# A change to a kernel

A Trainium2 kernel in Tile. Each change is traced through the code before it is run; then its result is given, and at the end why.

## The inputs

From the reference program:

~~~python
D_MODEL = 1024
BATCH = 1
SEQ = 256
DEPTH = 2
N_EVEN = (DEPTH + 1) // 2
N_ODD = DEPTH // 2
N_Q_HEADS = 8
N_KV_HEADS = 2
HEAD_DIM = 64
Q_GROUP = N_Q_HEADS // N_KV_HEADS
WINDOW = 128
ATTN_BLOCK = 128
ALIBI_MAX = 8.0
CONV_WIDTH_B = D_MODEL // 2
CONV_GROUPS_B = 8
CONV_K_B = 3
Q_DIM = N_Q_HEADS * HEAD_DIM
KV_DIM = N_KV_HEADS * HEAD_DIM
EVEN_IN = Q_DIM + 2 * KV_DIM + 3 * CONV_WIDTH_B
EVEN_MIX = Q_DIM + CONV_WIDTH_B
EVEN_SPLITS = (Q_DIM, Q_DIM + KV_DIM, Q_DIM + 2 * KV_DIM, Q_DIM + 2 * KV_DIM + CONV_WIDTH_B, Q_DIM + 2 * KV_DIM + 2 * CONV_WIDTH_B)
LRU_WIDTH = D_MODEL
LRU_HEADS = 8
LRU_HEAD_DIM = LRU_WIDTH // LRU_HEADS
CONV_K_C = 4
LRU_C = 8.0
D_FF = (D_MODEL * 7) // 2
N_EXPERTS = 8
TOP_K = 2
MOE_BLOCK = 128
NORM_EPS = 1e-6
NEG_INF = -1e30
MIX_WIDTH = D_MODEL
FOX_HEADS = MIX_WIDTH // (4 * HEAD_DIM)
MOBA_HEADS = MIX_WIDTH // (4 * HEAD_DIM)
RWKV_HEADS = MIX_WIDTH // (2 * HEAD_DIM)
FOX_WIDTH = FOX_HEADS * HEAD_DIM
RWKV_DECAY_LORA = 64
def setup_inputs(seed=0):
    out = dict(first_inputs(seed))
    for name, value in second_inputs(seed + 1).items():
        if name != "x":
            out[name + "_2"] = value
    return out
def setup_inputs(seed=0):
    import zlib
    import numpy as np
    out = dict(_drawn_inputs(seed))
    spreads = {}
    factors = {'hy_q_gain': 6.197,
     'hy_k_gain': 3.004,
     'rg_gate_a_b': 6.388,
     'rg_gate_x_b': 8.0,
     'ffn1_norm_2': 4.118,
     'mix_norm_2': 2.913,
     'fox_q_gain_2': 8.0,
     'fox_k_gain_2': 8.0,
     'moba_q_gain_2': 8.0,
     'moba_k_gain_2': 8.0,
     'rwkv_k_k_2': 7.026,
     'rwkv_ln_w_2': 6.002,
     'rwkv_ln_b_2': 5.882,
     'xattn_norm_2': 8.0,
     'xattn_mem_norm_2': 8.0,
     'xattn_q_gain_2': 8.0,
     'xattn_k_gain_2': 8.0,
     'ffn2_norm_2': 5.72}
    for name, (base, spread) in spreads.items():
        noise = np.random.default_rng([zlib.crc32(name.encode()), seed]).standard_normal(out[name].shape)
        drawn = base * np.exp(spread * noise) if base else spread * noise
        out[name] = __import__('jax').numpy.asarray(drawn.astype(out[name].dtype))
    for name, factor in factors.items():
        out[name] = (out[name] * factor).astype(out[name].dtype)
    return out
~~~

## The kernel

This version passes the check below. Parts that the changes do not touch are left out, as marked.

~~~python
import math
from contextlib import ExitStack, contextmanager, nullcontext
import concourse.bass as bass
import concourse.tile as tile
from concourse import mybir
FT = mybir.dt.float32
FR = mybir.dt.float32r
I32 = mybir.dt.int32
AF = mybir.ActivationFunctionType
OP = mybir.AluOpType
AX = mybir.AxisListType
P = 128
S = 256
D = 1024
KT = D // P
SLOTS = {"":19,"f":11,"g":14}
FILL = ((2,2,3,1),(4,0,3,1),(4,0,3,1),(4,0,3,1),(4,0,3,1))
FILL0 = 0
RING = 6
AHEAD = 5
SPLIT = 1
WHI = 6
PFILL = (10,6,4,0)
SFILL = 1
XFILL = 3
LG = (4, 4, 4, 4)
LF = (0, 0, 1, 11)
EPS = 1e-6
NEG = -1e30
class Norm:
    def __init__(self, K, x, gcol, raw=False):
        self.K, self.gcol, self.raw = K, gcol, raw
        self.xv = x if callable(x) else lambda b, lo, hi: x[:, b, lo:hi]
        self.hT = []
        self.ss = K.work.tile([P, 2, 2], FT, name="ss", tag="ss", bufs=2)
    def half(self, half):
        K, nc, xv = self.K, self.K.nc, self.xv
        if half == 0 and not self.raw:
            hh, hl = (K.v2(K.ring.tile([P, 2048], FR, name=n, tag="ring")) for n in ("hTh", "hTl"))
            self.hT = [(hh[:, k, :], hl[:, k, :]) for k in range(KT)]
        for kk in range(2):
# ... lines 42 to 49 left out
            for j in range(2):
# ... lines 51 to 55 left out
                nc.scalar.activation(t[0], o, AF.Identity, scale=g)
                nc.vector.scalar_tensor_tensor(t[1], o, g, t[0].bitcast(FT), op0=OP.mult, op1=OP.subtract)
        sq = K.w4("sq")
        for b in range(2):
            nc.scalar.activation(sq, xv(b, half * 512, (half + 1) * 512), AF.Square, accum_out=self.ss[:, half, b:b + 1])
    def stats(self):
        K, nc = self.K, self.K.nc
        v = K.work.tile([P, 2], FT, name="nv", tag="nv", bufs=2)
        nc.vector.tensor_tensor(v, self.ss[:, 0], self.ss[:, 1], op=OP.add)
        nc.vector.tensor_scalar(v, v, 1.0 / D, EPS, op0=OP.mult, op1=OP.add)
        self.v = v
        self.r = K.work.tile([P, 2], FT, name="rstd", tag="rstd", bufs=4)
        K.rsqrt(self.r, v, 2)
    def rows(self):
        K, nc = self.K, self.K.nc
        pr = K.ps("pr", tag="acc")
        for b in range(2):
            nc.tensor.transpose(pr[:, b * P:(b + 1) * P], self.r[:, b:b + 1].to_broadcast([P, P]), K.ident)
        self.rbc = K.work.tile([P, S], FT, name="rbc", tag="rbc", bufs=2)
        nc.vector.tensor_copy(self.rbc, pr[:, :S])
    def start(self, loads):
        K = self.K
# ... lines 78 to 82 left out
        for half in range(2):
            for i, t in enumerate(loads):
                for j in range(t[0][0].shape[-1] // P):
                    for k in range(4 * half, 4 * half + 4):
                        K.mm3(p[i][:, j * S:(j + 1) * S], [u[:, j * P:(j + 1) * P] for u in t[k]], self.hT[k],
                              False, k == KT - 1 and (j + 1) * P == t[0][0].shape[-1])
                if half == 0 and i == 0:
                    self.half(1)
                    self.stats()
        self.rows()
        return p
class Kern:
    def __init__(self, ctx, tc, a):
        self.tc, self.nc, self.a = tc, tc.nc, a
        self.lane = ""
        self.kv, self.aside = {}, {}
        self.table, self.others = None, []
        pool = lambda n, b, **kw: ctx.enter_context(tc.tile_pool(name=n, bufs=b, **kw))
        self.consts = pool("consts", 1)
        self.ring = pool("ring", RING)
        self.whi = pool("whi", WHI)
        self.work = pool("work", 2)
        self.psum = pool("psum", 4, space=bass.MemoryType.PSUM)
    def ps(self, name, dtype=FT, tag="ps", shape=(P, 512)):
        tag = self.lane or tag
        return self.psum.tile(list(shape), dtype, name=name, tag=tag, bufs=2)
    @contextmanager
    def on(self, lane):
        self.lane, old = lane, self.lane
        yield
        self.lane = old
    def fill(self, lane, n=None):
        with self.on(lane):
            while self.aside.get(lane) and n != 0:
                if next(self.aside[lane], self) is self:
                    self.aside[lane] = None
                n = None if n is None else n - 1
    def act(self, out, in_, func, **kw):
        i = self.nc.scalar.activation(out, in_, func, **kw)
        if func in (AF.Exp, AF.Ln):
            if self.table:
                self.behind(i, self.table)
        else:
            self.others.append(i)
    def behind(self, i, before):
        self.tc.add_manual_dep(i.ins, before.ins.name, mybir.DependencyInfo(
            mybir.DependencyClass.NoSync, mybir.DependencyReason.DATA), reason="tables")
    def logs(self):
        self.table = self.nc.scalar.preload_act_table_set("natural_log_exp_and_others")
        for i in self.others:
            self.behind(self.table, i)
        self.others = []
    def wload(self, w, k0, nk, c0, nc_, pieces=1, between=None):
        return self.wsplit(self.wfetch(w, k0, nk, c0, nc_, pieces, between), nk, nc_)
    def wfetch(self, w, k0, nk, c0, nc_, pieces=1, between=None):
        nc = self.nc
        src = w[k0 * P:(k0 + nk) * P, c0:c0 + nc_].rearrange("(k p) c -> p k c", p=P)
        t = self.ring.tile([P, 2048], FT, name="wt", tag="ring")
        tv, q = t[:, :nk * nc_].rearrange("p (k c) -> p k c", c=nc_), nk // pieces
        for i in range(pieces):
            nc.sync.dma_start(tv[:, i * q:(i + 1) * q], src[:, i * q:(i + 1) * q])
            if between and i == 0:
                between()
        return t
    def wsplit(self, t, nk, nc_):
        nc = self.nc
        out = []
        step = max(1, 1024 // nc_)
        for k in range(0, nk, step):
            n = min(step, nk - k)
            h = self.whi.tile([P, 1024], FR, name="wh", tag="whi")
            lo = self.whi.tile([P, 1024], FR, name="wl", tag="wlo")
            m, s = slice(0, n * nc_), slice(k * nc_, (k + n) * nc_)
            nc.scalar.activation(h[:, m], t[:, s], AF.Copy)
            nc.vector.tensor_tensor(lo[:, m], t[:, s], h.bitcast(FT)[:, m], op=OP.subtract)
            out += [[u[:, i * nc_:(i + 1) * nc_] for u in (h, lo)] for i in range(n)]
        return out
    def mm3(self, out, l, r, first, last):
        nc = self.nc
        nc.tensor.matmul(out, l[0], r[0], start=first, stop=False)
        nc.tensor.matmul(out, l[0], r[1], start=False, stop=False)
        nc.tensor.matmul(out, l[1], r[0], start=False, stop=last)
    def setup(self):
        nc, c = self.nc, self.consts
        jp = c.tile([P, P], FT, name="jp")
        nc.gpsimd.iota(jp, pattern=[[1, P]], base=0, channel_multiplier=-1, allow_small_or_imprecise_dtypes=True)
        self.jp = jp
        self.ident = c.tile([P, P], FT, name="ident")
        nc.vector.tensor_scalar(self.ident, jp, 0.0, None, op0=OP.is_equal)
        self.ones = c.tile([P, P], FT, name="ones")
        nc.vector.memset(self.ones, 1.0)
        self.bones = c.tile([P, P], FT, name="bones")
# ... lines 175 to 177 left out
        self.zero = c.tile([1, P], FR, name="zero")
        nc.vector.tensor_scalar(self.zero, jp[0:1, 0:1].to_broadcast([1, P]), 0.0, None, op0=OP.mult)
        self.magic = c.tile([P, 16], I32, name="magic")
        nc.vector.memset(self.magic, 0x5F1FFFF9)
    def pack(self, name, specs, dma):
        nc = self.nc
        st = self.w4("rows", P)
        if any(ap.shape[1] % P and ap.shape[1] != 64 for _, ap in specs):
            nc.gpsimd.memset(st, 0.0)
        col = self.consts.tile([P, sum(len(keys) * -(-ap.shape[1] // P) for keys, ap in specs)], FT, name=name)
        r = 0
        out = {}
        for keys, ap in specs:
# ... lines 191 to 195 left out
            elif n % P == 0:
                dma.dma_start(st[r:r + m * k, :], ap.rearrange("m (k c) -> (m k) c", c=P))
            else:
                for i in range(m):
                    s = r + i * k
# ... lines 201 to 209 left out
    def first_columns(self):
        self.colN = self.pack("colN", [(["norm_mix0", "norm_mix1"], self.a["norm_mix"])], self.nc.sync)
    def block1_columns(self):
        a = self.a
        self.colA = self.pack("colA", [
            (["norm_ffn0", "norm_ffn1"], a["norm_ffn"]),
            ([f"hy_conv{k}" for k in range(3)], a["hy_conv_w"][0]),
            (["hy_q_gain"], a["hy_q_gain"]), (["hy_k_gain"], a["hy_k_gain"])], self.nc.sync)
    def block2_columns(self):
# ... lines 219 to 226 left out
        for key in ("w0", "a0", "k_k", "k_a", "r_k", "ln_w", "ln_b"):
            v = a[f"rwkv_{key}_2"]
            spec.append((two(key), v.rearrange("l h d -> l (h d)") if key == "r_k" else v))
        self.colC = self.pack("colC", spec, self.nc.gpsimd)
    def rsqrt(self, out, v, n, rep=1):
        nc = self.nc
        t = self.work.tile([P, 2, 8], FT, name="nwt", tag="nwt", bufs=4)
        g = self.work.tile([P, 8], I32, name="nwg", tag="nwg", bufs=4)
        nc.vector.tensor_scalar(g[:, :n], v.bitcast(I32), 1, None, op0=OP.arith_shift_right)
        nc.vector.tensor_tensor(g[:, :n], self.magic[:, :n], g[:, :n], op=OP.subtract)
        y = g[:, :n].bitcast(FT)
        for i, (a, b) in enumerate(((1.68191391, -0.703952253), (1.5, -0.5))):
            nc.vector.tensor_tensor(t[:, 0, :n], y, y, op=OP.mult)
            nc.vector.scalar_tensor_tensor(t[:, 0, :n], t[:, 0, :n], b, v, op0=OP.mult, op1=OP.mult)
            o, u = out if i else t[:, 1, :n], t[:, 0, :n]
            if i and rep > 1:
                u, y = (z[:, :, None].to_broadcast([P, n, rep]) for z in (u, y))
            nc.vector.scalar_tensor_tensor(o, u, a, y, op0=OP.add, op1=OP.mult)
            y = o
    def advance(self):
        self.cur = self.subs.pop(0) if self.subs else None
        return next(self.cur) if self.cur else None
    def go(self, x, subs, out):
        self.subs, self.out = subs, out
        n = self.advance()
        n.half(0)
        while self.cur:
            cur = self.cur
            for _ in cur:
                pass
            assert cur is not self.cur
    def store(self, x, h):
        o = self.out.rearrange("(b p) d -> p b d", p=P)
        self.nc.sync.dma_start(o[:, :, h * 512:(h + 1) * 512], x[:, :, h * 512:(h + 1) * 512])
    def out_acc(self):
        t = [self.ps("acc", tag=g) for g in ("f", "f", "g", "g")]
        return [[t[2 * h + b] for h in range(2)] for b in range(2)]
    def out_chunk(self, acc, lhs, w, first):
        for _ in self.out_chunky(acc, lhs, w, first):
            pass
    def out_chunky(self, acc, lhs, w, first):
        for i in range(len(lhs)):
            for b in range(2):
                for h in range(2):
                    self.mm3(acc[b][h], [t[:, b * P:(b + 1) * P] for t in lhs[i]],
                             [u[:, h * 512:(h + 1) * 512] for u in w[i]], first and i == 0, False)
                    yield
    def finish(self, x, acc, lhs, w, scale, first=False):
        nc = self.nc
        n = len(lhs)
        nxt = self.advance()
        def mm(h, b):
            for i in range(n):
                self.mm3(acc[b][h], [t[:, b * P:(b + 1) * P] for t in lhs[i]],
                         [u[:, h * 512:(h + 1) * 512] for u in w[i]], first and i == 0, i == n - 1)
        def add(h, b):
            xv = x[:, b, h * 512:(h + 1) * 512]
            nc.vector.scalar_tensor_tensor(xv, acc[b][h], scale if isinstance(scale, float) else scale[:, b:b + 1], xv,
                                           op0=OP.mult, op1=OP.add)
        for b in range(2):
# ... lines 287 to 289 left out
        if nxt:
            nxt.half(0)
        else:
            self.store(x, 0)
        mm(1, 1)
        for b in range(2):
            add(1, b)
        if not nxt:
            self.store(x, 1)
    def w4(self, name, n=512, dt=FT, bufs=None):
        assert n <= 512
        return self.work.tile([P, n], dt, name=name, tag="s" + self.lane, bufs=SLOTS[self.lane])
    def proj2(self, w, c0, hT, name, load=None, tag="ps"):
        t = load or self.wload(w, 0, KT, c0, 256)
        p = self.ps(name, tag=tag)
        for j in range(2):
            for k in range(KT):
                self.mm3(p[:, j * S:(j + 1) * S], [u[:, j * P:(j + 1) * P] for u in t[k]], hT[k], k == 0, k == KT - 1)
        return p
    def proj2y(self, w, c0, hT, name):
        t = self.wload(w, 0, KT, c0, 256)
        p = self.ps(name)
        for j in range(2):
            for k in range(KT):
                self.mm3(p[:, j * S:(j + 1) * S], [u[:, j * P:(j + 1) * P] for u in t[k]], hT[k], k == 0, k == KT - 1)
                if k % 2:
                    yield
        return p
    def bc2(self, r):
        return r[:, None, :].to_broadcast([P, 2, S])
    @staticmethod
    def v2(t):
        return t.rearrange("p (j s) -> p j s", s=S)
    def split2(self, src, hh, hl):
        self.nc.scalar.activation(hh, src, AF.Copy)
        self.nc.vector.tensor_tensor(hl, src, hh.bitcast(FT), op=OP.subtract)
    def headnorm(self, q, n, width):
        sq = self.w4("hn_sq")
        self.nc.scalar.activation(sq[:, :n * S], q, AF.Square)
        return self.head_rsqrt(sq, n, width, 1.0 / width, EPS)
    def token_rsqrt(self, sq, width, nv):
# ... lines 331 to 333 left out
        for i in range(2 * n):
            nc.tensor.matmul(p[:, i * h:(i + 1) * h], sq[i // 4][:, i % 4 * P:(i % 4 + 1) * P],
                             self.bones[:, 0:P:64] if h == 2 else self.ones[:, 0:1], start=True, stop=True)
        e = self.work.tile([P, 2], FT, name="hn_e", tag="hn_e", bufs=2)
        nc.vector.tensor_scalar(e, nv, EPS, None, op0=OP.mult)
        t = self.work.tile([P, 2 * n * h], FT, name="tn_t", tag="tn_t", bufs=2)
# ... lines 340 to 344 left out
    def head_rsqrt(self, v, n, width, scale, eps, op=OP.add):
# ... lines 346 to 348 left out
        for i in range(2 * n):
            nc.tensor.matmul(p[:, i * h:(i + 1) * h], v[:, i * P:(i + 1) * P],
                             self.bones[:, 0:P:64] if h == 2 else self.ones[:, 0:1], start=True, stop=True)
        t = self.work.tile([P, 8], FT, name="hn_t", tag="hn_t", bufs=4)
        nc.vector.tensor_scalar(t[:, :m], p[:, :m], scale, eps, op0=OP.mult, op1=op)
        if h == 1:
            self.rsqrt(t[:, :m], t[:, :m], m)
        else:
            self.rsqrt(v[:, :n * S].rearrange("p (m c) -> p m c", c=width), t[:, :m], m, width)
        for i in range(2 * n):
            l = t[:, i:i + 1].to_broadcast([P, P]) if h == 1 else v[:, i * P:(i + 1) * P]
            nc.tensor.transpose(p[:, i * P:(i + 1) * P], l, self.ident)
        return p[:, :n * S]
    def ffn(self, x, gcol, wg, g0, wu, u0, wd, F, scale, hooks={}):
        nc = self.nc
        n = Norm(self, x, gcol())
        load = lambda c: [self.wload(wg, 0, KT, g0 + c, 256), self.wload(wu, 0, KT, u0 + c, 256)]
        t = load(0)
        yield n
# ... lines 368 to 370 left out
        if scale != 1.0:
            rs = self.work.tile([P, 2], FT, name="rs", tag="rs", bufs=2)
            nc.vector.tensor_scalar(rs, r, scale, None, op0=OP.mult)
        acc = None
        prev = None
        for c in range(0, F, 256):
            if c:
                t = load(c)
                p = [self.proj2(None, 0, n.hT, "pg", t[i]) for i in range(2)]
            t1 = self.v2(self.w4("ft1"))
            nc.vector.tensor_tensor(t1, self.v2(p[0]), self.bc2(rbc), op=OP.mult)
            self.act(t1, t1, AF.Silu)
            hid = self.mul_split(p[1], t1.rearrange("p j s -> p (j s)"))
            if c // 256 in hooks:
                hooks[c // 256]()
            if prev is not None:
                acc = acc or self.out_acc()
                self.out_chunk(acc, prev, self.wload(wd, (c - 256) // P, 2, 0, D), c == 256)
            prev = [[u[:, j * S:(j + 1) * S] for u in hid] for j in range(2)]
        self.finish(x, acc, prev, self.wload(wd, (F - 256) // P, 2, 0, D), rs)
    def mul_split(self, a, b):
        nc = self.nc
        t = self.w4("ms")
        nc.vector.tensor_tensor(t, a, b, op=OP.mult)
        hh = self.w4("msh", dt=FR)
        hl = self.w4("msl", dt=FR)
        nc.scalar.activation(hh, t, AF.Copy)
        nc.vector.tensor_tensor(hl, t, hh.bitcast(FT), op=OP.subtract)
        return hh, hl
    def outproj(self, x, parts, scale):
        acc = self.out_acc()
        for i, (lhs, w) in enumerate(parts[:-1]):
            self.out_chunk(acc, lhs, w(), i == 0)
        self.finish(x, acc, parts[-1][0], parts[-1][1](), scale, len(parts) == 1)
    def attn4(self, *args, **kw):
        g = self.attn4y(*args, **kw)
        while True:
            try:
                next(g)
            except StopIteration as e:
                return e.value
    def attn4y(self, Q, K, V, bias, sink=None, extra=None, y=None):
        nc = self.nc
        y = y or (self.w4("ayh", dt=FR), self.w4("ayl", dt=FR))
        S_, P_ = [None] * 4, [None] * 4
        def scores(h):
# ... lines 417 to 426 left out
            sm = self.work.tile([P, 4, 2], FT, name="at_m", tag="at_m", bufs=4)
# ... lines 428 to 443 left out
        def transposed(h):
            pp = self.ps("pp", tag="acc")
            for i in range(3):
                nc.tensor.transpose(pp[:, i * P:(i + 1) * P], S_[h][:, i * P:(i + 1) * P], self.ident)
            P_[h] = self.w4("at_pt", 384)
            nc.scalar.activation(P_[h], pp[:, :384], AF.Copy)
        def values(t):
            yp = self.ps("yp", tag="acc")
            for b in range(2):
                for kb in range(b + 1):
                    for hh in range(2):
                        i = b + kb
                        nc.tensor.matmul(yp[hh * 64:hh * 64 + 64, b * P:(b + 1) * P], V(t, hh, kb),
                                         P_[2 * t + hh][:, i * P:(i + 1) * P], start=kb == 0, stop=kb == b)
            self.split2(yp[:, :S], *[u[:, t * S:(t + 1) * S] for u in y])
# ... lines 459 to 463 left out
    def tok_major(self, v, n, name):
        nc = self.nc
        out = self.w4(name, 2 * n * P)
        o = out.rearrange("p (b c) -> p b c", b=2)
        for b in range(2):
            p = self.ps("tm", tag="acc")
            for t in range(n):
                nc.tensor.transpose(p[:, t * P:(t + 1) * P], v[:, t * S + b * P:t * S + (b + 1) * P], self.ident)
            nc.scalar.activation(o[:, b], p[:, :n * P], AF.Copy)
        return o
    def hybrid(self, x, second):
# ... lines 475 to 480 left out
        C = self.colA
# ... lines 482 to 490 left out
        sinks = self.work.tile([P, 8], FT, name="sinks", tag="sinks", bufs=1)
        nc.gpsimd.dma_start(sinks, a["hy_sinks"][0:1].to_broadcast([P, 8]))
        gq = self.work.tile([P, 1], FT, name="gq", tag="gq", bufs=1)
# ... lines 494 to 508 left out
        def query(pr):
            q1 = qn[pr]
            nc.vector.tensor_tensor(self.v2(q1), self.v2(pq[pr]), self.bc2(rbc), op=OP.mult)
            rq = self.headnorm(q1, 2, 64)
            nc.vector.scalar_tensor_tensor(q1, q1, gq, rq, op0=OP.mult, op1=OP.mult)
        def attention(pr):
            def bias(s, sp, t, hh):
                h = 4 * pr + 2 * t + hh
                nc.vector.scalar_tensor_tensor(s, dn, 2.0 ** -(h + 1), sp, op0=OP.mult, op1=OP.add)
            return self.attn4y(lambda t: qn[pr][:, t * S:(t + 1) * S], lambda t: kd[:, pr * S:(pr + 1) * S],
                               lambda t, hh, b: vt[:, b, pr * 64:pr * 64 + 64], bias,
                               sink=lambda t, hh: sinks[:, 4 * pr + 2 * t + hh:4 * pr + 2 * t + hh + 1], y=ys[pr])
# ... lines 521 to 532 left out
        def attend(pr):
            out[pr] = yield from attention(pr)
        self.aside["g"], self.aside["f"] = attend(0), attend(1)
        def step(k=None):
            for lane in "gf":
                self.fill(lane, k)
# ... lines 539 to 564 left out
    def lru_setup(self):
# ... lines 566 to 571 left out
        c = self.consts.tile([P, 2, 8], FT, name="lruc")
        t = self.work.tile([P, 5, 8], FT, name="lrut", tag="lrut", bufs=1)
# ... lines 574 to 588 left out
    def lru(self, x):
# ... lines 590 to 596 left out
        TS = lambda j: slice(j * S, (j + 1) * S)
        Y = []
        def gates():
            for pr in range(4):
                p = yield from self.proj2y(w, pr * 256, hT, "py")
                Y.append(self.w4("lru_y"))
                nc.vector.tensor_tensor(self.v2(Y[pr]), self.v2(p), self.bc2(rbc), op=OP.mult)
        self.aside = {"f": self.memory(0) if "mem_2" in a else None, "g": gates()}
        G = [self.wload(a[f"rg_gate_{k}_w"][0].rearrange("h i j -> (h i) j"), 0, KT, 0, P) for k in "ax"]
        XC, RG, IG = [], [], []
# ... lines 607 to 630 left out
        TH = []
# ... lines 632 to 641 left out
        last = [nc.scalar.activation(th, th, AF.Sqrt, scale=-1.0) for th in TH][-1]
        for lane in "gf":
            self.fill(lane)
        parts = []
        for pr in range(4):
# ... lines 647 to 652 left out
            nc.vector.tensor_tensor_scan(XC[pr], aa, th, 0.0, op0=OP.mult, op1=OP.add)
            self.behind(nc.scalar.activation(Y[pr], Y[pr], AF.Gelu_apprx_tanh), last)
            y = self.mul_split(Y[pr], XC[pr])
            parts.append(([[u[:, TS(j)] for u in y] for j in range(2)], lambda pr=pr: self.wload(wo, 2 * pr, 2, 0, D)))
        self.outproj(x, parts, 1.0)
    NE = 8
    FE = 3584
    def moe_setup(self):
        nc, c = self.nc, self.consts
        self.iota = c.tile([P, P], FT, name="iota")
        nc.gpsimd.iota(self.iota, pattern=[[1, P]], base=0, channel_multiplier=0, allow_small_or_imprecise_dtypes=True)
        self.desc = c.tile([P, 2, 8], FT, name="desc")
        nc.gpsimd.iota(self.desc, pattern=[[0, 2], [-1, 8]], base=8, channel_multiplier=0,
                       allow_small_or_imprecise_dtypes=True)
        self.wr = c.tile([P, KT, self.NE], FT, name="wr")
        nc.gpsimd.dma_start(self.wr, self.a["moe_router"][0].rearrange("(k p) e -> p k e", p=P))
    def route(self, x, n):
# ... lines 670 to 673 left out
        small = lambda n, k=8: self.work.tile([P, 2, k], FT, name="r_" + n, tag="r_" + n, bufs=1)
# ... lines 675 to 694 left out
        e = small("e", 1)
        nc.vector.tensor_tensor(e, m[:, :, 1:2], m[:, :, 0:1], op=OP.subtract)
        nc.scalar.activation(e, e, AF.Exp)
        nc.vector.tensor_scalar(g[:, :, 1:2], e, 1.0, None, op0=OP.add)
        nc.vector.reciprocal(g[:, :, 0:1], g[:, :, 1:2])
        nc.vector.tensor_tensor(g[:, :, 1:2], e, g[:, :, 0:1], op=OP.mult)
        M, G = small("M"), small("G")
# ... lines 702 to 705 left out
        before = self.w4("before", P)
        nc.vector.tensor_scalar(before, self.jp, 0.0, None, op0=OP.is_gt)
# ... lines 708 to 713 left out
        most = self.work.tile([P, 1], FT, name="most", tag="most", bufs=1)
# ... lines 715 to 718 left out
        mi = self.work.tile([P, 1], I32, name="mosti", tag="mosti", bufs=1)
        nc.vector.tensor_copy(mi, most)
        self.G, self.rank, self.most = G, rk, mi
        xs = []
        for b in range(2):
            xs.append([])
            for h in range(2):
                hi = self.w4("xsh", dt=FR)
                nc.scalar.activation(hi, x[:, b, h * 512:(h + 1) * 512], AF.Identity, scale=r[:, b:b + 1])
                xs[b].append(hi)
        self.xs, self.xr = xs, r
    def lows(self, x):
        xs = []
        for b in range(2):
            xs.append([])
            for h in range(2):
                lo = self.w4("xsl", dt=FR)
                self.nc.vector.scalar_tensor_tensor(lo, x[:, b, h * 512:(h + 1) * 512], self.xr[:, b:b + 1],
                                                    self.xs[b][h].bitcast(FT), op0=OP.mult, op1=OP.subtract)
                xs[b].append((self.xs[b][h], lo))
        return xs
    def pair(self, e0, off, gcol, xs):
        nc = self.nc
        oh = []
        for b in range(2):
            o = self.w4("oneh", 256, dt=FR)
            for i in range(2):
                nc.vector.tensor_scalar(o[:, i * P:(i + 1) * P], self.iota, float(off),
# ... lines 747 to 750 left out
        for kk in range(KT // 2):
            p = self.ps("pxg", tag="f")
            for j in range(2):
                k = 2 * kk + j
                n = 0
                for b in range(2):
                    for part in range(2):
                        nc.tensor.matmul(p[:, j * S:(j + 1) * S], xs[b][k // 4][part][:, (k % 4) * P:(k % 4 + 1) * P],
                                         oh[b], start=n == 0, stop=n == 3)
                        n += 1
            hi, lo = self.w4("xgh", dt=FR), self.w4("xgl", dt=FR)
            for j in range(2):
                k = 2 * kk + j
                sl = slice(j * S, (j + 1) * S)
                nc.scalar.activation(hi[:, sl], p[:, sl], AF.Identity, scale=gcol[:, k:k + 1])
                nc.vector.scalar_tensor_tensor(lo[:, sl], p[:, sl], gcol[:, k:k + 1], hi.bitcast(FT)[:, sl],
                                               op0=OP.mult, op1=OP.subtract)
                xg.append((hi[:, sl], lo[:, sl]))
        p = self.ps("pot", tag="f")
        for i in range(2):
            for b in range(2):
                nc.tensor.transpose(p[:, (i * 2 + b) * P:(i * 2 + b + 1) * P], oh[b].bitcast(FT)[:, i * P:(i + 1) * P],
                                    self.ident)
        t = self.w4("onehT", dt=FR)
        nc.scalar.activation(t, p, AF.Copy)
        oT = [t[:, :256], t[:, 256:]]
        p = self.ps("pgs", tag="f")
# ... lines 778 to 781 left out
        gs = self.work.tile([P, 2], FT, name="gs", tag="gs", bufs=2)
        nc.vector.tensor_copy(gs, p[:, :2])
        return xg, gs, oT
    def expert(self, x, e, xg, gs, oT, end, ahead):
        nc, a = self.nc, self.a
        wg, wu, wd = (a[n][0, e] for n in ("moe_w_gate", "moe_w_up", "moe_w_down"))
        i = e % 2
        lhs = [[u[:, i * P:(i + 1) * P] for u in t] for t in xg]
        ya, prev = None, None
        for c in range(0, self.FE + 512, 512):
            if c < self.FE:
                pg, pu = self.ps("pg"), self.ps("pu")
                for q, w in ((pg, wg), (pu, wu)):
                    for kh in range(2):
                        t = ahead.pop(0) if ahead else self.wfetch(w, 4 * kh, 4, c, 512)
                        t = t if isinstance(t, list) else self.wsplit(t, 4, 512)
                        for k in range(4):
                            self.mm3(q, lhs[4 * kh + k], t[k], kh + k == 0, 4 * kh + k == KT - 1)
                s = self.w4("es")
                self.act(s, pg, AF.Silu)
                nc.vector.tensor_tensor(s, pu, s, op=OP.mult)
                pt = self.ps("pt", tag="acc")
                for j in range(4):
                    nc.tensor.transpose(pt[:, j * P:(j + 1) * P], s[:, j * P:(j + 1) * P], self.ident)
                hid = self.w4("eh", dt=FR), self.w4("el", dt=FR)
                self.split2(pt, *hid)
            if prev is not None:
                if ya is None:
                    ya = [self.ps("ya", tag="g") for _ in range(2)]
                k0 = (c - 512) // P
                for kh in range(2):
                    t = self.wload(wd, k0 + 2 * kh, 2, 0, D)
                    for h in range(2):
                        for k in range(2):
                            kt = k0 + 2 * kh + k
                            self.mm3(ya[h], [u[:, (2 * kh + k) * P:(2 * kh + k + 1) * P] for u in prev],
                                     [u[:, h * 512:(h + 1) * 512] for u in t[k]], kt == 0, kt == self.FE // P - 1)
            prev = hid
        nxt = None
        for h in range(2):
            y = self.w4("yh", dt=FR), self.w4("yl", dt=FR)
            nc.scalar.activation(y[0], ya[h], AF.Identity, scale=gs[:, i:i + 1])
            nc.vector.scalar_tensor_tensor(y[1], ya[h], gs[:, i:i + 1], y[0].bitcast(FT), op0=OP.mult, op1=OP.subtract)
            for b in range(2):
                p = self.ps("psc", tag="f")
                for n in range(2):
                    nc.tensor.matmul(p, oT[i][:, b * P:(b + 1) * P], y[n], start=n == 0, stop=n == 1)
                xv = x[:, b, h * 512:(h + 1) * 512]
                nc.vector.tensor_tensor(xv, p, xv, op=OP.add)
            if end and h == 0:
                nxt = self.advance()
                if nxt:
                    nxt.half(0)
            if end and not nxt:
                self.store(x, h)
    def experts(self, x, off, gcol, end, ahead):
        xs = []
        def inputs():
            if not xs:
                with self.on(""):
                    xs.extend(self.lows(x))
            return xs
        for e0 in range(0, self.NE, 2):
            with self.on("g") if e0 // 2 % 2 else nullcontext():
                t = self.pair(e0, off, gcol, inputs)
            for i in range(2):
                self.expert(x, e0 + i, *t, end and e0 + i == self.NE - 1, ahead)
    def moe(self, x):
        gcol = self.colA["norm_ffn1"]
        n = Norm(self, x, gcol, raw=True)
        yield n
        ahead = [self.wfetch(self.a[("moe_w_gate", "moe_w_up")[i // 2 % 2]][0, 0], i % 2 * 4, 4, i // 4 * 512, 512)
                 for i in range(AHEAD)]
        self.route(x, n)
        ahead[:SPLIT] = [self.wsplit(t, 4, 512) for t in ahead[:SPLIT]]
        most = self.nc.values_load(self.most[0:1, 0:1], min_val=0, max_val=S)
        with self.tc.If(most > P):
            ts = [u[:, :1].bitcast(FT) for t in ahead[:SPLIT] for j in (0, 2) for u in t[j]] + ahead[SPLIT:]
            kept = self.work.tile([1, len(ts)], FT, name="kept", tag="kept", bufs=1)
# ... lines 861 to 864 left out
    def block2_setup(self):
        nc, c = self.nc, self.consts
        px = self.w4("px", P, dt=I32).rearrange("p (i c) -> p i c", c=32)
        nc.gpsimd.iota(px[:, 0], pattern=[[0, 32]], base=0, channel_multiplier=1)
        nc.gpsimd.iota(px[:, 1], pattern=[[1, 32]], base=0, channel_multiplier=0)
        self.diag2 = c.tile([P, 2], I32, name="diag2")
# ... lines 871 to 877 left out
        for m in (1, 2, 4, 8, 16):
            t = c.tile([P, 32], I32, name=f"lvl{m}")
            w = self.work.tile([P, 32], FT, name="lw", tag="lw", bufs=2)
            nc.vector.tensor_tensor(w, pf[:, 0], pf[:, 1], op=OP.is_lt if m == 1 else OP.is_gt)
            nc.vector.scalar_tensor_tensor(w, pf[:, 2], float(m), w, op0=OP.is_ge, op1=OP.mult)
            nc.vector.scalar_tensor_tensor(t, pf[:, 2], float(2 * m), w, op0=OP.is_lt, op1=OP.mult)
            self.lvl.append(t)
        self.eye32 = c.tile([P, 32], FT, name="eye32")
        nc.vector.tensor_scalar(self.eye32, pf[:, 2], 0.0, None, op0=OP.is_equal)
        self.reset = c.tile([P, S], FT, name="reset")
        nc.vector.memset(self.reset, 1.0)
        nc.vector.memset(self.reset[:, 0:S:64], 0.0)
        self.mask3 = c.tile([P, 3, P], FT, name="mask3")
# ... lines 891 to 893 left out
        self.sel = c.tile([P, 4], FT, name="sel")
# ... lines 895 to 898 left out
    def rope_setup(self):
# ... lines 900 to 909 left out
        fcol = self.work.tile([P, 1], FT, name="fcol", tag="fcol", bufs=1)
# ... lines 911 to 924 left out
        self.sin = c.tile([P, S], FT, name="sin")
        self.cos = c.tile([P, S], FT, name="cos")
# ... lines 927 to 930 left out
        self.rotm = c.tile([P, P], FT, name="rotm")
# ... lines 932 to 936 left out
    def memory(self, l):
        nc, a, C = self.nc, self.a, self.colB
        wkv = a["xattn_w_kv_2"][l]
        mt = self.ring.tile([P, 2048], FT, name="mem", tag="ring").rearrange("p (b d) -> p b d", b=2)
# ... lines 941 to 957 left out
        for kh in range(2):
# ... lines 959 to 970 left out
    def xattn(self, x, l):
# ... lines 972 to 982 left out
        gq = self.work.tile([P, 1], FT, name="xgq", tag="xgq", bufs=1)
# ... lines 984 to 990 left out
        def scores(h):
# ... lines 992 to 996 left out
            sm = self.work.tile([P, 3, 2], FT, name="x_m", tag="x_m", bufs=4)
# ... lines 998 to 1007 left out
        def transposed(h):
            pp = self.ps("xpp", tag="g")
            for b in range(2):
                for kb in range(2):
                    nc.tensor.transpose(pp[:, kb * S + b * P:kb * S + (b + 1) * P],
                                        S_[h][:, b * S + kb * P:b * S + (kb + 1) * P], self.ident)
            P_[h] = self.w4("xpt")
            nc.scalar.activation(P_[h], pp, AF.Copy)
        def values(pr):
            yp = self.ps("xyp")
            for j in range(2):
                h = 2 * pr + j
                for kb in range(2):
                    nc.tensor.matmul(yp[:, j * S:(j + 1) * S], vs[kb][:, h * P:(h + 1) * P],
                                     P_[h][:, kb * S:(kb + 1) * S], start=kb == 0, stop=kb == 1)
            y = self.w4("xyh", dt=FR), self.w4("xyl", dt=FR)
            self.split2(yp, *y)
            parts.append(([[u[:, j * S:(j + 1) * S] for u in y] for j in range(2)],
                          lambda: self.wload(wo, 2 * pr, 2, 0, D)))
# ... lines 1027 to 1032 left out
    Z_FOX, Z_MOBA, Z_RWKV = 0, 772, 1540
    def softmax_heads(self, l, hT, rbc, c0, qg, kg, rope, bias=None, extra=None, sums=None):
        nc = self.nc
        w = self.a["mix_w_in_2"][l]
        g8 = self.work.tile([P, 1], FT, name="g8", tag="g8", bufs=2)
        nc.vector.tensor_scalar(g8, qg, 0.125, None, op0=OP.mult)
# ... lines 1039 to 1062 left out
            def bias(s, sp, t, hh):
                nc.vector.tensor_tensor(s, sp, mk, op=OP.add)
        return self.attn4y(lambda t: q[:, t * S:(t + 1) * S], lambda t: k[:, t * S:(t + 1) * S],
                           lambda t, hh, b: vt[:, b, t * P + hh * 64:t * P + hh * 64 + 64], bias, extra=extra)
    def fox(self, l, hT, rbc):
# ... lines 1068 to 1075 left out
        fb = self.work.tile([4, 1], FT, name="fb", tag="fb", bufs=2)
# ... lines 1077 to 1079 left out
        ct = self.work.tile([P, 2, 4], FT, name="fct", tag="fct", bufs=2)
        nc.vector.tensor_tensor(z, p[:4, :S], rbc[:4], op=OP.mult)
        def sums():
            nc.vector.tensor_scalar(z, z, fb, None, op0=OP.add)
            nc.vector.scalar_tensor_tensor(u, z, -1.0, z, op0=OP.mult, op1=OP.max)
            self.act(u, u, AF.Exp, scale=-1.0)
            self.act(u, u, AF.Ln, bias=1.0)
            nc.vector.scalar_tensor_tensor(z, z, 0.0, u, op0=OP.min, op1=OP.subtract)
            nc.vector.tensor_tensor_scan(c[:4], self.ones[:4, 0:1].to_broadcast([4, S]), z, 0.0, op0=OP.mult, op1=OP.add)
            nc.vector.tensor_copy(c[64:68], c[:4])
            p = self.ps("pct", tag="acc")
            for b in range(2):
                nc.tensor.transpose(p[:, b * 4:b * 4 + 4], c[:4, b * P:(b + 1) * P], self.ident[:4, :4])
            nc.vector.tensor_copy(ct, p[:, :8].rearrange("p (b h) -> p b h", b=2))
        mk = self.mask3.rearrange("p i k -> p (i k)")
        def extra(o, t, hh, b):
            r = slice(hh * 64, hh * 64 + 4)
            nc.tensor.matmul(o, self.sel[r, 2 * t + hh:2 * t + hh + 1].to_broadcast([4, P]), c[r, :(b + 1) * P],
                             start=True, stop=False)
        def bias(s, sp, t, hh):
            h = 2 * t + hh
            for b in range(2):
                o = slice(b * P, b * P + (b + 1) * P)
                nc.vector.scalar_tensor_tensor(s[:, o], sp[:, o], ct[:, b, h:h + 1], mk[:, o], op0=OP.add, op1=OP.add)
        return (yield from self.softmax_heads(l, hT, rbc, self.Z_FOX, C[f"fox_q{l}"], C[f"fox_k{l}"], False, bias, extra,
                                              sums))
    def moba(self, l, hT, rbc):
        C = self.colB
        return (yield from self.softmax_heads(l, hT, rbc, self.Z_MOBA, C[f"moba_q{l}"], C[f"moba_k{l}"], True))
    def rwkv_small(self, l):
        nc, a, C = self.nc, self.a, self.colC
        d = {}
        om = self.work.tile([P, 24], FT, name="om", tag="om", bufs=2)
# ... lines 1113 to 1121 left out
    def rwkv(self, l, hT, rbc, plo, pk0, done):
# ... lines 1123 to 1125 left out
        V = nc.vector
        mu, om = C[f"mu{l}"], d["om"]
        pc = lambda key, i: C[f"{key}{l}"][:, i:i + 1]
        HALF = lambda i: slice(i * 64, i * 64 + 64)
        TS = lambda j: slice(j * S, (j + 1) * S)
        def shifted(p, n, m0, name, rows=P):
            z, f = self.w4(name + "z"), self.w4(name)
            for j in range(n):
                V.tensor_tensor(z[:rows, TS(j)], p[:rows, TS(j)], rbc[:rows], op=OP.mult) if n == 1 else None
            if n == 2:
                V.tensor_tensor(self.v2(z), self.v2(p), self.bc2(rbc), op=OP.mult)
            for j in range(n):
                i = m0 + j
                nc.scalar.activation(f[:rows, TS(j)], z[:rows, TS(j)], AF.Identity, scale=om[:rows, i:i + 1])
                o = f[:rows, j * S + 1:(j + 1) * S]
                V.scalar_tensor_tensor(o, z[:rows, j * S:(j + 1) * S - 1], mu[:rows, i:i + 1], o, op0=OP.mult, op1=OP.add)
            return f
        pk1 = self.proj2(w, z0 + 768, hT, "pk", tag="f")
        lo = shifted(plo, 1, 12, "lo")
        self.act(lo[:64, :S], lo[:64, :S], AF.Tanh)
        self.fill("g", PFILL[0])
        def key(tp, p):
            k = shifted(p, 2, 4 + 2 * tp, "k")
            sq = self.w4("kksq")
            for j in range(2):
                nc.scalar.activation(sq[:, TS(j)], k[:, TS(j)], AF.Square, scale=pc("k_k", 2 * tp + j))
            return k, self.head_rsqrt(sq, 2, 64, 1.0, 1e-24, OP.max)
# ... lines 1153 to 1168 left out
        cmid = self.work.tile([P, 4, 2], FT, name="cmid", tag="cmid", bufs=2)
        cend = self.work.tile([P, 4, 2], FT, name="cend", tag="cend", bufs=2)
# ... lines 1171 to 1193 left out
        BE, KA, KS = [], [], []
        AR = [self.w4("ar").rearrange("p (b i s) -> p b i s", b=2, i=2) for _ in range(4)]
# ... lines 1196 to 1219 left out
        def rest():
# ... lines 1221 to 1236 left out
            g2 = self.ring.tile([P, 2, 512], FT, name="g2", tag="ring")
# ... lines 1238 to 1264 left out
        vt = lambda t, hh, b: VT[t // 2][:, b, (t % 2) * P + hh * 64:(t % 2) * P + hh * 64 + 64]
        def gram(lst, i, name, also=None, tag="acc", lane=""):
            res = []
            for hh in range(2):
# ... lines 1269 to 1287 left out
        GRP = [slice(g * 32, g * 32 + 32) for g in range(4)]
# ... lines 1289 to 1293 left out
        ND = pair("ND")
        def first(hh, tp, p):
            us = slice(4 * tp, 4 * tp + 4)
            for r in GRP:
                nc.scalar.activation(u3(ND[hh])[r, us], p.rearrange("p (n s) -> p n s", n=4)[r, :, r], AF.Copy)
            if tp:
                V.copy_predicated(u3(T2_[hh]), self.lvl[0][:, None, :].to_broadcast([P, 8, 32]), u3(ND[hh]))
                V.transpose(TI[hh], T2_[hh])
        NT = gram(BE, 0, "gN", first)
        nt = lambda t, hh, b: NT[hh][t // 2][:, t % 2, b]
        tb = [(u, u // 2, u % 2) for u in range(8)]
        for m in range(1, 5):
            n = 2 ** m
            cols = lambda x_: x_.rearrange("p (u q s c) -> p u q s c", s=2, c=n, u=x_.shape[-1] // 32)[:, :, :, 0, :]
            X = pair("X")
# ... lines 1309 to 1326 left out
        X = pair("X")
        TT = [self.w4("TT") for _ in range(2)]
# ... lines 1329 to 1371 left out
        GB = [gram_b(0)]
# ... lines 1373 to 1385 left out
        for b in range(2):
            R = self.w4("R")
# ... lines 1388 to 1418 left out
            if b == 0:
# ... lines 1420 to 1425 left out
                fac = self.work.tile([P, 4, 1], FT, name="fac", tag="fac", bufs=2)
# ... lines 1427 to 1476 left out
        def softmaxes():
            done["fox"] = yield from (yield from self.fox(l, hT, rbc))
            done["moba"] = yield from (yield from self.moba(l, hT, rbc))
            with self.on(""):
                done["acc"] = self.out_acc()
            for i, (name, k0) in enumerate((("fox", 0), ("moba", 6))):
                yield from self.out_chunky(done["acc"], done[name], ld(k0)(), i == 0)
# ... lines 1484 to 1486 left out
        for lane in "gf":
# ... lines 1488 to 1490 left out
STAGES = {
# ... lines 1492 to 1505 left out
def NEEDS(stages):
    base = {"norm_mix", "norm_ffn", "hy_conv_w", "hy_q_gain", "hy_k_gain"}
    if any("_" in s for s in stages):
        base |= set(BLOCK2)
    return sorted(base | {n for s in stages for n in STAGES[s.split("_")[0]]})
def build(tc, a, out, stages):
    with ExitStack() as ctx:
        K = Kern(ctx, tc, a)
        nc = tc.nc
        x = K.work.tile([P, 2, D], FT, name="x", tag="x", bufs=1)
        def load(h):
            nc.sync.dma_start(x[:, :, h * 512:(h + 1) * 512],
                              a["x"][0].rearrange("(b p) d -> p b d", p=P)[:, :, h * 512:(h + 1) * 512])
# ... lines 1519 to 1560 left out
ORDER = ["hybrid", "ffn0", "lru", "moe", "f1_0", "mix_0", "xa_0", "f2_0", "f1_1", "mix_1", "xa_1", "f2_1"]
def kernel(**inputs):
# ... lines 1563 to 1567 left out
    for name in NEEDS(ORDER) + ["x"]:
        v = np.ascontiguousarray(inputs[name])
        arrays[f"in_{name}"] = v
        aps[name] = nc.dram_tensor(f"in_{name}", v.shape, mybir.dt.from_np(v.dtype), kind="ExternalInput").ap()
    out = nc.dram_tensor("out", (1, S, D), FT, kind="ExternalOutput").ap()
# ... lines 1573 to 1577 left out
~~~

## The check

Each version is built for the chip and then run in the instruction-level simulator with its race detector on. The run must end, and the outputs must be finite and agree with the reference within bounds. A version can fail by a data race, a semaphore race, a deadlock, NaN or inf, wrong values, a read of memory that it has not written, or a refusal by the build. The simulator fills memory that was never written with NaN and refuses most reads of bytes that still belong to an earlier tile. Tile gives a tile its slot at its first write; tiles of one tag take their slots in the order in which the code first writes them, while other ready work may be reordered; a deadlock over slots is found when the kernel is built.

## Change 1, to the kernel above

~~~diff
--- before.py
+++ after.py
@@ -119,6 +119,7 @@
                 n = None if n is None else n - 1
     def act(self, out, in_, func, **kw):
         i = self.nc.scalar.activation(out, in_, func, **kw)
+        self.last_act = i
         if func in (AF.Exp, AF.Ln):
             if self.table:
                 self.behind(i, self.table)
@@ -126,7 +127,7 @@
             self.others.append(i)
     def behind(self, i, before):
         self.tc.add_manual_dep(i.ins, before.ins.name, mybir.DependencyInfo(
-            mybir.DependencyClass.NoSync, mybir.DependencyReason.DATA), reason="tables")
+            mybir.DependencyClass.NoSync, mybir.DependencyReason.DATA), reason="order")
     def logs(self):
         self.table = self.nc.scalar.preload_act_table_set("natural_log_exp_and_others")
         for i in self.others:
@@ -144,7 +145,7 @@
             if between and i == 0:
                 between()
         return t
-    def wsplit(self, t, nk, nc_):
+    def wsplit(self, t, nk, nc_, after=None):
         nc = self.nc
         out = []
         step = max(1, 1024 // nc_)
@@ -153,8 +154,12 @@
             h = self.whi.tile([P, 1024], FR, name="wh", tag="whi")
             lo = self.whi.tile([P, 1024], FR, name="wl", tag="wlo")
             m, s = slice(0, n * nc_), slice(k * nc_, (k + n) * nc_)
-            nc.scalar.activation(h[:, m], t[:, s], AF.Copy)
-            nc.vector.tensor_tensor(lo[:, m], t[:, s], h.bitcast(FT)[:, m], op=OP.subtract)
+            i = nc.scalar.activation(h[:, m], t[:, s], AF.Copy)
+            j = nc.vector.tensor_tensor(lo[:, m], t[:, s], h.bitcast(FT)[:, m], op=OP.subtract)
+            if after and k == after[0]:
+                for own, first in ((i, after[1]), (j, after[2])):
+                    if first is not None:
+                        self.behind(own, first)
             out += [[u[:, i * nc_:(i + 1) * nc_] for u in (h, lo)] for i in range(n)]
         return out
     def mm3(self, out, l, r, first, last):
@@ -296,9 +301,10 @@
             add(1, b)
         if not nxt:
             self.store(x, 1)
-    def w4(self, name, n=512, dt=FT, bufs=None):
+    def w4(self, name, n=512, dt=FT, lane=None):
         assert n <= 512
-        return self.work.tile([P, n], dt, name=name, tag="s" + self.lane, bufs=SLOTS[self.lane])
+        lane = self.lane if lane is None else lane
+        return self.work.tile([P, n], dt, name=name, tag="s" + lane, bufs=SLOTS[lane])
     def proj2(self, w, c0, hT, name, load=None, tag="ps"):
         t = load or self.wload(w, 0, KT, c0, 256)
         p = self.ps(name, tag=tag)
@@ -787,30 +793,32 @@
         wg, wu, wd = (a[n][0, e] for n in ("moe_w_gate", "moe_w_up", "moe_w_down"))
         i = e % 2
         lhs = [[u[:, i * P:(i + 1) * P] for u in t] for t in xg]
-        ya, prev = None, None
+        ya, prev, mul = None, None, None
         for c in range(0, self.FE + 512, 512):
             if c < self.FE:
                 pg, pu = self.ps("pg"), self.ps("pu")
                 for q, w in ((pg, wg), (pu, wu)):
                     for kh in range(2):
                         t = ahead.pop(0) if ahead else self.wfetch(w, 4 * kh, 4, c, 512)
-                        t = t if isinstance(t, list) else self.wsplit(t, 4, 512)
+                        late = (2, None, mul) if q is pg and kh == 0 and mul is not None else None
+                        t = t if isinstance(t, list) else self.wsplit(t, 4, 512, late)
                         for k in range(4):
                             self.mm3(q, lhs[4 * kh + k], t[k], kh + k == 0, 4 * kh + k == KT - 1)
-                s = self.w4("es")
+                s = self.w4("es", lane="f")
                 self.act(s, pg, AF.Silu)
-                nc.vector.tensor_tensor(s, pu, s, op=OP.mult)
+                silu = self.last_act
+                mul = nc.vector.tensor_tensor(s, pu, s, op=OP.mult)
                 pt = self.ps("pt", tag="acc")
                 for j in range(4):
                     nc.tensor.transpose(pt[:, j * P:(j + 1) * P], s[:, j * P:(j + 1) * P], self.ident)
-                hid = self.w4("eh", dt=FR), self.w4("el", dt=FR)
+                hid = self.w4("eh", dt=FR, lane="f"), self.w4("el", dt=FR, lane="f")
                 self.split2(pt, *hid)
             if prev is not None:
                 if ya is None:
                     ya = [self.ps("ya", tag="g") for _ in range(2)]
                 k0 = (c - 512) // P
                 for kh in range(2):
-                    t = self.wload(wd, k0 + 2 * kh, 2, 0, D)
+                    t = self.wsplit(self.wfetch(wd, k0 + 2 * kh, 2, 0, D), 2, D, (0, silu, None) if kh and c < self.FE else None)
                     for h in range(2):
                         for k in range(2):
                             kt = k0 + 2 * kh + k
@@ -819,7 +827,7 @@
             prev = hid
         nxt = None
         for h in range(2):
-            y = self.w4("yh", dt=FR), self.w4("yl", dt=FR)
+            y = self.w4("yh", dt=FR, lane="f"), self.w4("yl", dt=FR, lane="f")
             nc.scalar.activation(y[0], ya[h], AF.Identity, scale=gs[:, i:i + 1])
             nc.vector.scalar_tensor_tensor(y[1], ya[h], gs[:, i:i + 1], y[0].bitcast(FT), op0=OP.mult, op1=OP.subtract)
             for b in range(2):
~~~

### Trace

1. The diff in order.
 - `act` stores `self.last_act = i`; a Python attribute only.
 - `behind` changes its `reason` string.
 - `wsplit` gains `after=None`, keeps both instructions as `i` and `j`, and at `k == after[0]` adds NoSync edges; tags "whi" and "wlo" are unchanged.
 - `w4` loses `bufs` and gains `lane`; the tag is "s" + lane with `SLOTS[lane]`.
 - `expert`, gate and up: `mul` starts as None, and `late = (2, None, mul)` goes to the gate's first `wsplit`.
 - `expert`, hidden tiles: `es`, `eh`, `el` move to tag "sf" (11 slots); `silu` and `mul` are recorded.
 - `expert`, down weights: the second half gets `(0, silu, None)` when `c < self.FE`.
 - `expert`, tail: the `yh` and `yl` tiles move to "sf".

2. Names and handles. `behind` uses `i.ins` and `before.ins.name`. `act` already passes the return of `nc.scalar.activation` to it; the Vector handles come from `nc.vector.tensor_tensor`, a builder of the same kind. `silu` is set at c=0, and its first reader is at c=512. `mul` is None at c=0, so `late` is None there. At c=3584, the last trip, the gate block is skipped and the down condition `c < self.FE` is false. In `wsplit`, `i` inside the list comprehension has its own scope. Every printed caller of `w4` leaves `bufs` unset, and the old body never used it. Nothing is unbound.

3. Do the edges fire where intended? Gate split: nk=4, nc_=512, step = 1024 // 512 = 2, so k is 0 and 2; `k == 2` matches the second piece. Down split: nk=2, nc_=1024, step 1, k is 0 and 1; `k == 0` matches the first piece. For a gate edge, `first` is None for `i`, so only `j`, on Vector, follows `mul`, on Vector. For a down edge only `i`, on Scalar, follows `silu`, on Scalar. Both ends of every edge sit on one engine, so a NoSync edge is an order in one queue. The Trainium skill states that the ScalarE and VectorE queues are strict FIFO.

4. Could an edge hide a real data dependency that needs a semaphore? `mul` writes the `es` tile and reads `pu`; the delayed `j` reads `wt` and `wh` and writes `wl`. `silu` reads `pg` and writes `es`; the delayed `i` reads `wt` and writes `wh`. No byte is shared within a pair, so nothing needs a semaphore between them, and each tile's own dependencies remain tracked by access.

5. Trips with the `ahead` list. AHEAD=5 fetches gate kh 0 and 1, up kh 0 and 1, then gate kh=0 at c=512. SPLIT=1 makes only the first a list. At c=512 the fifth item is a plain tile, so `wsplit(t, 4, 512, late)` runs with the c=0 `mul`. A list would skip the edge, but the list item occurs only where `late` is None. The remaining conditional lines of `moe` are left out; the edges all join instructions of one `expert` call, so no edge crosses from one call to another.

6. Is there a cycle through slots? The sensitive edge is the down one: in trip n, the second down split waits for silu(n). silu(n) is the first write of `es`, so it needs a slot. The `ya` matmuls of trip n release the previous `eh` and `el`, and they need that down split. If `es` could get a slot only from the previous `eh` and `el`, silu would wait for the matmuls and the matmuls for silu.

7. That would be a threat under the old tag. With lane "" there are 19 slots; the four `xsh` and four `xsl` tiles are 8, and `pair` writes 2 `oneh`, 8 `xgh`/`xgl` and 1 `onehT`. After the `oneh` pair is released, 8 + 9 = 17 remain, leaving 2 slots for `eh` and `el`, and the next `es` would need them back. The diff moves exactly these tiles to "sf", so the count has to be made there.

8. Count in "sf", 11 slots. c=0: `es` 1; it dies after the four transposes; `eh`, `el` make at most 3. c=512: the previous pair 2, `es` 1, the new pair 2, so at most 5 even if `es` is not yet released. A middle trip, c=1536: the pair of c=512 was consumed by the `ya` matmuls of the c=1024 trip, earlier in the code; again 5. At c=3584: one pair. Tail: h=0 writes 2 and h=1 writes 2, at most 4, plus a last pair at most 2, so 6. silu(n) itself needs only 3 slots, two of them held by the previous pair.

9. What else holds "sf" during the experts? `lru` runs `memory(0)` in lane "f" and drains it with `self.fill(lane)`; its results may live until `xattn`. The deciding lines of `memory` are left out. The printed readers in `xattn` use `vs[kb]`, two tiles of four heads by 128 columns; keys of four heads by 256 tokens would take two more. With 4 held, 7 remain, against 5 in the loop and 6 in the tail. `pair` runs in "" or "g", so it takes no "sf" slot. The cycle of step 6 would need at least 9 held slots, and no printed line holds so many.

10. Other slots for the edges. The delayed gate `wl` waits for mul(n-1), which needs `pg` and `pu` of trip n-1, whose splits come earlier in "whi" and "wlo". The delayed down `wh` waits for silu(n), which needs only the gate splits of trip n, earlier again. In PSUM, `pg` and `pu` share tag "ps" with 2 slots; silu and mul release them before the next trip's pair. Every new edge points from earlier code to later code, so code order remains feasible.

11. Values and space. The gating product, the transposes and the `mm3` operands are unchanged, as are the shapes [P, 512]. "sf" already exists with 11 slots of 512 four-byte elements, so it does not grow. `lhs` and `prev` still hold the same tile objects, so no reader sees an unwritten tile.

12. Weighing. The riskiest new access is the `es` write in "sf", coupled to the down split by the silu edge; the line closing it is `s = self.w4("es", lane="f")`, with 11 slots against 5 or 6 used and a few held by memory. The unseen `memory` tiles leave a small chance of a build-time deadlock. The forecast is a pass.

Verdict before the run: it passes the check (chance of passing: 86 in 100).

### Result

The version deadlocked.

~~~text
DeadlockException: Deadlock detected!
Tile g8_31716 (needed by I-31717, InstTensorScalarPtr from kernel.py::1046) is waiting for a slot of tag 'g8' (without tag= or offset=, a tile's tag is its name) of pool 'work' (bufs=2); all of that tag's slots are held by g8_24622, g8_25679.
Tile xgq_34324 (needed by I-34325, InstTensorScalarPtr from kernel.py::992) is waiting for a slot of tag 'xgq' (without tag= or offset=, a tile's tag is its name) of pool 'work' (bufs=1); all of that tag's slots are held by xgq_27230.
Tile es_5283 (needed by I-5095, BassTileConditionalBlock from kernel.py::866) is waiting for a slot of tag 'sf' of pool 'work' (bufs=11); only 4 of that tag's slots are held (by xk_4399, xk_4636, xv_4732, xv_4734), but this control-flow block can't start until as many are free as its body uses.
If the tiles on a line above must be live at the same time, raise bufs= for their tag or give some of them another tag.
  line 1581, in kernel: with tile.TileContext(nc) as tc:
~~~

## Trying a fix

The message puts `es_5283` in tag 'sf', 11 slots, four held by `xk_4399`, `xk_4636`, `xv_4732` and `xv_4734`. The conditional block cannot start until as many are free as its body uses; seven are free, so the body uses more. The holders are likely the output of `memory(0)`, kept for `xattn`, which comes after the block: each side waits for the other. The three `lane="f"` lines put the body in that tag. The `g8` and `xgq` lines are likely later work caught behind it. One repair is a tag that no tile holds across the block. Lane "" holds 8 + 9 tiles beside an expert, and the `silu` edge forbids its squeeze. Tag 'sg' already serves `pair` in the body: 9 pair tiles and at most 5 here fit its 14.

~~~diff
--- before.py
+++ after.py
@@ -805,5 +805,5 @@
                         for k in range(4):
                             self.mm3(q, lhs[4 * kh + k], t[k], kh + k == 0, 4 * kh + k == KT - 1)
-                s = self.w4("es", lane="f")
+                s = self.w4("es", lane="g")
                 self.act(s, pg, AF.Silu)
                 silu = self.last_act
@@ -812,5 +812,5 @@
                 for j in range(4):
                     nc.tensor.transpose(pt[:, j * P:(j + 1) * P], s[:, j * P:(j + 1) * P], self.ident)
-                hid = self.w4("eh", dt=FR, lane="f"), self.w4("el", dt=FR, lane="f")
+                hid = self.w4("eh", dt=FR, lane="g"), self.w4("el", dt=FR, lane="g")
                 self.split2(pt, *hid)
             if prev is not None:
@@ -828,5 +828,5 @@
         nxt = None
         for h in range(2):
-            y = self.w4("yh", dt=FR, lane="f"), self.w4("yl", dt=FR, lane="f")
+            y = self.w4("yh", dt=FR, lane="g"), self.w4("yl", dt=FR, lane="g")
             nc.scalar.activation(y[0], ya[h], AF.Identity, scale=gs[:, i:i + 1])
             nc.vector.scalar_tensor_tensor(y[1], ya[h], gs[:, i:i + 1], y[0].bitcast(FT), op0=OP.mult, op1=OP.subtract)
~~~

The body no longer takes an 'sf' slot, so the memory tiles may stay. In 'sg' the tight case is an odd pair: nine pair tiles, two previous hidden tiles, then `es` or the new two, 13 in code order and 14 if `es` lingers. The tail needs 13. The new edges still point forward, and SBUF does not grow. The risk is an unseen tile held in 'sg' across the block, unlikely since the body used that tag before. Chance of passing: 87 in 100.

The patched version passed the check.

The run confirms that moving the five tiles from 'sf' to 'sg' cures the build's refusal; the patched version was not run on a chip. That `memory(0)` made the holders, and that nothing holds 'sg' across the block, were guesses at left-out lines. The deadlock feared in lane "" was not run. The try's "at most 5 here" is a count in code order: it leaves out that one expert's tail may overlap the next expert's start, and the pass does not show it to be the peak. The change's edges and its move off "s" stay; odd pairs now have fewer free 'sg' slots for writing ahead.

## Why change 1 failed

The deciding rule comes from the message: a control-flow block starts only once as many slots of a tag are free as its body uses. The former kernel was protected because these five tiles sat in tag "s", and its printed experts' code wrote nothing to 'sf'. Tiles kept for `xa_0`, which `ORDER` puts after `moe`, could therefore stay there while the block ran.

On a chip. The build stops while the instructions are being ordered, so no program exists and nothing reaches a chip.

The trace in hindsight. Step 9 drew safety from too narrow a test: "The cycle of step 6 would need at least 9 held slots". It estimated four held tiles and seven free slots correctly, but tested only a cycle inside the body. It assumed that the body may take slots one at a time. `with self.tc.If(most > P):` was printed, and no step asked what such a block needs before it starts; step 5 only skirted its left-out lines.

Step 8's peaks are also only counts in code order. It never let the next expert's `es`, `eh` and `el`, up to 5 by its own count, overlap the tail's four `y` tiles. That gives a possible 9 where free slots allow it (not run).

Step 10's "code order remains feasible" falls with the block's demand, and step 12 rated the true danger as a small chance. The patched version keeps the edges of steps 3 to 6 and passes, so those were not the fault.

To carry over. When tiles written inside a `tc.If` body move to another tag, compare that tag's slots with what the body uses plus every tile held across the block for readers after it. A peak count along the body's code order is not enough.
